# A change to a kernel

A Trainium2 kernel in raw Bass. Each change is traced through the code before it is run; then its result is given, and at the end why.

## The inputs

From the reference program:

~~~python
D_MODEL = 2048
BATCH = 1
SEQ = 256
DEPTH = 2
W_CONV = D_MODEL // 2
HEAD_DIM = 64
N_Q_HEADS = (D_MODEL // 2) // HEAD_DIM
N_KV_HEADS = N_Q_HEADS // 4
GQA_GROUP = N_Q_HEADS // N_KV_HEADS
W_ATT = N_Q_HEADS * HEAD_DIM
W_KV = N_KV_HEADS * HEAD_DIM
W_MIX = W_CONV + W_ATT
IN_SPLITS = [W_CONV, W_CONV, W_CONV, W_ATT, W_KV, W_KV, W_ATT]
W_IN = sum(IN_SPLITS)
CONV_WIDTH = 31
CONV_PAD = CONV_WIDTH // 2
WINDOW = 128
BLK = 128
NUM_BUCKETS = 32
MAX_DISTANCE = 128
PLE_DIM = 256
EPS = 1e-6
NEG = -1e30
N_MIXERS = 2
BLOCK = 128
NEG_INF = -1e30
RMS_EPS = 1e-6
FOX_HEAD_DIM = 64
FOX_HEADS = D_MODEL // FOX_HEAD_DIM
FOX_WIDTH = FOX_HEADS * FOX_HEAD_DIM
FOX_IN = 4 * FOX_WIDTH + FOX_HEADS
SWA_HEAD_DIM = 64
SWA_Q_HEADS = D_MODEL // SWA_HEAD_DIM
SWA_KV_HEADS = SWA_Q_HEADS // 8
SWA_GROUP = SWA_Q_HEADS // SWA_KV_HEADS
SWA_WINDOW = 128
SWA_WIDTH = SWA_Q_HEADS * SWA_HEAD_DIM
SWA_KV_WIDTH = SWA_KV_HEADS * SWA_HEAD_DIM
ROPE_THETA = 500000.0
def setup_inputs(seed=0):
    out = dict(first_inputs(seed))
    for name, value in second_inputs(seed + 1).items():
        if name != "x":
            out[name + "_2"] = value
    return out
def setup_inputs(seed=0):
    import zlib
    import numpy as np
    out = dict(_drawn_inputs(seed))
    spreads = {}
    factors = {'norm_g': 5.873,
     'conv_b': 4.519,
     'cln_g': 7.49,
     'cln_b': 8.0,
     'sink': 8.0,
     'pe_g': 4.456,
     'norm_g_2': 6.484,
     'swa_sinks_2': 35.066,
     'final_g_2': 7.501}
    for name, (base, spread) in spreads.items():
        noise = np.random.default_rng([zlib.crc32(name.encode()), seed]).standard_normal(out[name].shape)
        drawn = base * np.exp(spread * noise) if base else spread * noise
        out[name] = __import__('jax').numpy.asarray(drawn.astype(out[name].dtype))
    for name, factor in factors.items():
        out[name] = (out[name] * factor).astype(out[name].dtype)
    return out
~~~

## The kernel

This version passes the check below. Parts that the changes do not touch are left out, as marked.

~~~python
from contextlib import ExitStack, contextmanager
import numpy as np
import concourse.bass as bass
from concourse import mybir
F32 = mybir.dt.float32
F32R = mybir.dt.float32r
ALU = mybir.AluOpType
ACT = mybir.ActivationFunctionType
AX = mybir.AxisListType
P = 128
S = 256
D = 2048
KT = D // P
NB = S // P
CH = 512
CT = CH // P
RING = 4
PK = 2
PIECES = KT // PK
AHEAD = 3
HD = 64
GH = CH // HD
QSCALE = float(HD) ** -0.5
EPS = 1e-6
NEG = -1e30
WC = 1024
CC = WC // P
TAPS = 31
PAD = TAPS // 2
SP_ = S + 2 * PAD
# ... lines 31 to 34 left out
CM = 3 * P
FH = 32
# ... lines 37 to 39 left out
        act_step=8, att_done=8, bias_in=48, dve_step=16, gate_act=1, gemm_done=32, gemm_free=4,
        masked=1, maxed=1, mb_free=1, normed=8, o_ready=2, ob_free=1, operand_ready=1, ot_done=2,
        ot_used=1, pool_step=1, pt_done=8, s_free=8, scored=8, t_free=8, w_rounded=32, w_split=32,
        w_used=32, weights_ready=8, y_rounded=1),
    "swa": dict(
        act_step=9, att_done=8, dve_step=19, gate_act=1, gemm_done=16, gemm_free=2, keys_in=48,
# ... lines 46 to 53 left out
        self.sems, self.per = sems, per
# ... lines 55 to 57 left out
    def inc(self, name, by=1):
        self.n[name] = self.n.get(name, 0) + by
        self.latest = name
        return self.sems[name], by
    def dma(self, name):
        self.n[name] = self.n.get(name, 0) + 16
        return self.sems[name], 16
    def again(self, name, back=0):
        v = self.n.get(name, 0) - back
        if v < 1:
            raise ValueError(f"a wait for {v} {name}")
        for reg, per in self.loops:
            if per.get(name):
                v = reg * per[name] + v
        return self.sems[name], v
    def see(self, name, by=1):
        self.skip(name, by)
        return self.again(name)
    def own(self):
        return self.again(self.latest)
    def skip(self, name, by=1):
        self.n[name] = self.n.get(name, 0) + by
    @contextmanager
    def loop(self, eng, name, turns):
        before = dict(self.n)
# ... lines 83 to 96 left out
def row_to_partitions(ap, n):
    return bass.AP(tensor=ap.tensor, offset=ap.offset, ap=[[0, n]] + [list(d) for d in ap.ap])
def two_blocks(nc, x, p, norm_g, w_in, conv_w, conv_b, cln_g, cln_b, sink, rel_bias, w_out, w_pe, pe_g,
               w_pg, final_g, norm_g_2, fox_w_in_2, fox_b_f_2, fox_w_out_2, swa_w_in_2, swa_sinks_2,
               swa_w_out_2, final_g_2, ident_c, tri_c, onehot_c, band_c, masks_c, rope_c, rot_c, out):
    depth = w_in.shape[0]
    per_layer = 11 + 4 + 4 + 4
    with ExitStack() as ctx:
        def sb(name, shape, dt=F32):
            return ctx.enter_context(nc.sbuf_tensor(name, [P] + shape, dt))
        def bank(name, n=1):
            return ctx.enter_context(nc.psum_tensor(name, [P, n * CH], F32))
        stage = sb("stage", [RING, PK * CH])
        w_hi = sb("w_hi", [RING, PK * CH], F32R)
        w_lo = sb("w_lo", [RING, PK * CH], F32R)
# ... lines 112 to 122 left out
        turned = sb("turned", [CT, S])
        glu = sb("glu", [CC, SP_])
# ... lines 125 to 127 left out
        cm = sb("cm", [GH, CM])
        ident = sb("ident", [P])
        ones = sb("ones", [P])
        minus_half = sb("minus_half", [1])
        rs = sb("rs", [S + NB])
        rs2 = sb("rs2", [S + NB])
        diag = sb("diag", [NB, P])
        diag2 = sb("diag2", [NB, P])
        mean = sb("mean", [S])
        gains = sb("gains", [8, KT])
# ... lines 138 to 141 left out
        mx = sb("mx", [GH, NB])
# ... lines 143 to 145 left out
        den = sb("den", [GH, NB])
# ... lines 147 to 151 left out
        bf = cacc[0:FH, 2, P:P + 1]
        lf_rows, lf_scratch = cacc[0:FH, 6, :], cacc[0:FH, 7, :]
        nck = cacc[0:FH, 5, :]
        tri = cacc[:, 4, :]
# ... lines 156 to 161 stand in the diff
        G = [bank("g0", 2), bank("g1", 2)]
        SB = bank("scores")
        TB = bank("weights_t")
        OB = bank("att_out")
        MB = bank("misc")
        def x_bank(g, n):
            return ((G[1][:, (n // 2) * CH:(n // 2 + 1) * CH], (SB, TB)[n // 2])[g % 2])[:, (n % 2) * S:(n % 2 + 1) * S]
        rel_d = nc.dram_tensor("rel_scratch", [16, REL], F32, kind="Internal").ap()
        ck_d = nc.dram_tensor("ck_scratch", [FH, S], F32, kind="Internal").ap()
        k_d = nc.dram_tensor("k_scratch", [4, HD, S], F32, kind="Internal").ap()
        v_d = nc.dram_tensor("v_scratch", [S, 4 * HD], F32, kind="Internal").ap()
        names = """w_rounded w_split w_used gemm_free operand_ready
            dve_step act_step pool_step x_in0 x_in1 x_in2 x_in3 gains_in gains_turned gains_done x_turned consts_in consts2_in tables_in rel_ready rel_out rel_bias_done
            bias_in scored s_free maxed weights_ready pt_done t_free att_done normed ob_free mb_free
            gate_act glu_zeroed ident_in glu_done conv_act ln_sum ln_bc ln_used ln_sq ln_var ln_pow ln_scaled az_act
# ... lines 177 to 183 stand in the diff
        sems |= {f"w_loaded{i}": ctx.enter_context(nc.semaphore(f"w_loaded{i}")) for i in range(RING)}
        sems["gemm_done"] = sems["w_used"]
        for c in PER.values():
            for i in range(RING):
                c[f"w_loaded{i}"] = 16 * c["w_used"] // RING
# ... lines 189 to 198 left out
        HP = PIECES // 2
        LAYER_PIECES = 11 * PIECES + 4 + 8 * PIECES
        INORDER = tuple(range(PIECES))
        EARLY, LATE = INORDER[:6], INORDER[6:]
        block = ctx.enter_context(nc.Block())
        @block.sync
        def _(sp):
            t = Tally(sems, PER)
            piece = [0]
            def load(src):
# ... lines 209 to 214 stand in the diff
                dst = dst.rearrange("p (k n) -> p k n", k=src.shape[1])
                if len(src.shape) == 4:
                    for i in range(2):
                        sp.dma_start(dst[:, :, i * S:(i + 1) * S], src[:, :, i, :]).then_inc(*t.dma(f"w_loaded{slot}"))
                else:
                    sp.dma_start(dst, src).then_inc(*t.dma(f"w_loaded{slot}"))
            def chunk(w, col, order=INORDER, before=None):
                for n, i in enumerate(order):
                    if before and n in before:
                        before[n]()
                    load(w(PK * i, PK * i + PK, col))
# ... lines 226 to 228 left out
            def x_part(g):
                def go():
                    cols = slice(g * CH, (g + 1) * CH)
                    sp.dma_start(u[:, :].rearrange("p (b d) -> p b d", b=NB)[:, :, cols],
                                 x[0].rearrange("(b p) d -> p b d", p=P)[:, :, cols]).then_inc(*t.dma(f"x_in{g}"))
                return go
            def fetch(dst, src):
                sp.dma_start(dst, src).then_inc(*t.dma("consts_in"))
            def consts():
                L = lambda ap: ap.rearrange("l (k p) -> (l k) p", p=P)
                one = lambda ap: ap.rearrange("(k p) -> k p", p=P)
                at = depth * KT
# ... lines 241 to 261 left out
                    sp.sem_inc(sems["waited"], 1)
                    sp.wait_ge(*t.again("maxed"))
                    sp.sem_inc(sems["waited"], 1)
# ... lines 265 to 267 left out
                    sp.sem_inc(sems["waited"], 1)
# ... lines 269 to 294 left out
            def fox_attention(g):
                def fox_bias():
                    sp.wait_ge(*t.again("ck_out"))
                    sp.sem_inc(sems["waited"], 1)
                    sp.wait_ge(*t.again("maxed"))
                    sp.sem_inc(sems["waited"], 1)
                    src = ck_d.rearrange("(g c) s -> g c s", c=GH)[g]
# ... lines 302 to 321 left out
            def swa_keys(g):
                sp.wait_ge(*t.again("keys_out"))
                sp.sem_inc(sems["waited"], 1)
                sp.wait_ge(*t.again("att_done"))
                sp.sem_inc(sems["waited"], 1)
                for i in range(2):
                    sp.dma_start(kk[i * HD:(i + 1) * HD, 0, 0:S], k_d[g]).then_inc(*t.dma("keys_in"))
                sp.dma_start(v[:, :, 0:HD], v_d.rearrange("(b p) (g e) -> p g b e", p=P, e=HD)[:, g]).then_inc(*t.dma("keys_in"))
            chunk(wkv, 0)
            chunk(wq, 0)
            t.skip("keys_out", 3 * 16)
            with t.loop(sp, "swa", 3) as g:
                chunk(wg_d, g, before={7: lambda: swa_keys(g)})
                chunk(wq_d, g + 1)
# ... lines 336 to 350 stand in the diff
            return slice(g * n, (g + 1) * n) if isinstance(g, int) else bass.ds(g * n, n)
        def half(j):
            return (j % 2) * HD
        def q_of(j, b):
            return q[half(j):half(j) + HD, j // 2, b * P:(b + 1) * P]
        def score_cols(kind, b):
            if kind == "full":
                return b * S, S
            return (0, P) if b == 0 else (P, S)
        @block.tensor
# ... lines 361 to 367 stand in the diff
                for n in range(PK):
                    k = order * PK + n
                    st, end = first and n == 0, last and n == PK - 1
                    mm = None
                    c0 = n * CH
                    terms = ((w_hi, xh), (w_lo, xh), (w_hi, xl))
                    if kind in ("T", "KV"):
                        for j in range(CT if kind == "T" else 2):
                            for m, (w, xx) in enumerate(terms):
# ... lines 377 to 382 stand in the diff
                            for m, (w, xx) in enumerate(terms):
                                at = b * CH if kind == "N" else CH + b * S
                                col = c0 if kind == "N" else c0 + S
                                mm = pe.matmul(acc[:, at:at + width], xx[:, k, b * P:(b + 1) * P],
                                               w[:, slot, col:col + width],
                                               start=st and m == 0 and (kind == "N" or b == 0), stop=end and m == 2,
                                               skip_group_check=True)
                    if n == PK - 1:
                        mm.then_inc(*t.inc("w_used"))
                    if slots:
# ... lines 393 to 399 stand in the diff
                    t.skip("gemm_free")
                work = work or {}
                for n, i in enumerate(order[:pieces]):
# ... lines 403 to 409 stand in the diff
                pe.wait_ge(*t.again("gemm_free", 1))
            def stats(sums=1):
                def go():
                    pe.wait_ge(*t.see("ssq_done", 4 * sums))
                    pe.wait_ge(*t.again(misc_reader[0]))
                    for i in range(sums):
                        for b in range(NB):
                            mm = pe.matmul(MB[:, i * NB + b:i * NB + b + 1], q[:, i, b * P:(b + 1) * P], ones[:, 0:1],
                                           start=i + b == 0, stop=True, skip_group_check=True)
                    mm.then_inc(*t.inc("stat_done"))
                    t.skip("var_ready")
                    misc_reader[0] = "var_ready"
                return go
            def spread_rs(roots=(diag,)):
                def go():
                    pe.wait_ge(*t.see("rs_ready"))
                    pe.wait_ge(*t.again(misc_reader[0]))
                    for i, root in enumerate(roots):
                        mm = pe.matmul(MB[:, i * S:(i + 1) * S], ones[:, :], root[:, :, :].rearrange("p b s -> p (b s)"),
                                       start=i == 0, stop=True, skip_group_check=True)
                    mm.then_inc(*t.inc("rs_spread"))
                    t.skip("rs_taken")
                    misc_reader[0] = "rs_taken"
                return go
            def scores(kind, i, keys, extra=None):
                def go():
# ... lines 436 to 441 left out
                    for b in range(NB):
                        c, n = score_cols(kind, b)
                        for j in (2 * i, 2 * i + 1):
                            mm = pe.matmul((SB, TB)[j % 2][:, c:c + n], q_of(j, b), keys(j)[:, 0:n], start=b == 0, stop=True,
                                           skip_group_check=True)
# ... lines 447 to 454 left out
            def turn(kind, i):
                def go():
                    pe.wait_ge(*t.again("t_free"))
                    pe.wait_ge(*t.see("normed", 2))
                    for j in (2 * i, 2 * i + 1):
                        for n, (kb, qb) in enumerate(tiles(kind)):
                            c, _ = score_cols(kind, qb)
# ... lines 462 to 609 left out
            for k in range(KT):
                for m, (w, xx) in enumerate(((w_hi, A[0]), (w_lo, A[0]), (w_hi, A[1]))):
                    mm = pe.matmul(OB[0:FH, 0:S], w[:, slot, k * FH:(k + 1) * FH], xx[:, k, :],
                                   start=k == 0 and m == 0, stop=k == KT - 1 and m == 2)
            mm.then_inc(*t.inc("w_used"))
            def turn_lf():
                pe.wait_ge(*t.see("consts2_in", 16 * 5))
                pe.wait_ge(*t.see("lf_done"))
                for b in range(NB):
                    mm = pe.transpose(OB[:, S + b * FH:S + (b + 1) * FH], lf_rows[:, b * P:(b + 1) * P], ident[0:FH, 0:FH])
                mm.then_inc(*t.inc("lf_turned"))
            def running_sums():
# ... lines 622 to 627 left out
                mm = pe.matmul(OB[0:FH, S + P:2 * S], ck[:, 1, 1, :], tri[:, 0:P], start=False, stop=True,
                               skip_group_check=True)
# ... lines 630 to 643 left out
            def turn_keys():
# ... lines 645 to 649 left out
            def turn_q():
                taken()
                pe.wait_ge(*t.again("s_free"))
                pe.wait_ge(*t.again("t_free"))
# ... lines 654 to 656 left out
                pe.matmul(SB[:, :], rot, q[:, 2:4, :].rearrange("p a b -> p (a b)"), start=True, stop=True).then_inc(*t.inc("roped"))
                t.skip("rope_used")
                t.skip("s_free")
            def swa_there():
                pe.wait_ge(*t.see("q_roped"))
                pe.wait_ge(*t.see("keys_in", 48))
            swa_keys = lambda j: kk[half(j):half(j) + HD, 0, 0:S]
# ... lines 664 to 694 stand in the diff
        def g4(parity):
            return G[parity][:, :].rearrange("p (j s) -> p j s", j=CT)
        @block.vector
        def _(dve):
            t = Tally(sems, PER)
            def split():
                if not t.loops and t.n["w_split"] >= RING + TOTAL:
                    return
                slot = t.n["w_split"] % RING
                dve.wait_ge(*t.see("w_rounded"))
                dve.tensor_tensor(w_lo[:, slot, :], stage[:, slot, :], w_hi[:, slot, :].bitcast(F32), ALU.subtract).then_inc(*t.inc("w_split"))
            def chunk(hooks=None, pieces=PIECES):
                for i in range(pieces):
                    split()
                    for step in (hooks or {}).get(i, ()):
                        step()
            def evac(parity, how, pieces=PIECES):
                def go():
                    dve.wait_ge(*t.see("gemm_done", pieces))
                    dve.wait_ge(*t.again("gemm_free"))
                    how(g4(parity))
# ... lines 716 to 728 left out
                        dve.tensor_scalar(v[:, b, 0:S], g[:, 2 + b, :], rs[:, S + b:S + b + 1], None, ALU.mult).then_inc(*t.inc("gemm_free" if b else "dve_step"))
                return how
            def var():
                def go():
                    dve.wait_ge(*t.see("stat_done"))
                    dve.wait_ge(*t.own())
                    dve.tensor_scalar(rs[:, S:], MB[:, 0:NB], 1.0 / D, EPS, ALU.mult, ALU.add).then_inc(*t.inc("var_ready"))
                return go
# ... lines 737 to 741 left out
            def add_squares(g, i=0, sums=1):
# ... lines 743 to 746 left out
                    dve.tensor_tensor(s_[:, 0:2, :], s_[:, 0:2, :], s_[:, 2:4, :], ALU.add).then_inc(*t.inc("dve_step"))
# ... lines 748 to 751 left out
                        dve.tensor_tensor(s_[:, 0, :], s_[:, 0, :], s_[:, 1, :], ALU.add).then_inc(*t.inc("dve_step"))
# ... lines 753 to 756 left out
                def go():
                    for k in range(4 * g, 4 * g + 4):
                        dve.wait_ge(*t.see("x_rounded"))
                        dve.scalar_tensor_tensor(out=dst[1][:, k, :], in0=h[:, k, :], scalar=gain(k),
                                                 in1=dst[0][:, k, :].bitcast(F32), op0=ALU.mult,
                                                 op1=ALU.subtract).then_inc(*t.inc("operand_ready" if k % 4 == 3 else "dve_step"))
# ... lines 763 to 776 left out
                    dve.sem_inc(sems["waited"], 1)
# ... lines 778 to 783 left out
                def go():
                    dve.wait_ge(*t.own())
                    s8 = spread(sink_ap, 1, NB)
                    dve.tensor_tensor(top[:, :, :], mx[:, :, :], s8, ALU.max).then_inc(*t.inc("dve_step"))
                    dve.wait_ge(*t.own())
                    dve.tensor_scalar(nbias[:, :, :], top[:, :, :], -1.0, None, ALU.mult).then_inc(*t.inc("dve_step"))
                    dve.tensor_tensor(es[:, :, :], s8, top[:, :, :], ALU.subtract).then_inc(*t.inc("maxed"))
                    t.skip("pt_done", GH)
                    t.skip("weights_ready", GH)
# ... lines 793 to 798 left out
                        dve.tensor_tensor(d, d, es[:, 4 * lot:4 * lot + 4, :], ALU.add).then_inc(*t.inc("dve_step"))
# ... lines 800 to 817 left out
                def go():
                    dve.wait_ge(*t.see("y_rounded"))
                    dve.tensor_tensor(dst_lo, src, dst_hi.bitcast(F32), ALU.subtract).then_inc(*t.inc("operand_ready"))
                return go
            def x_new(g):
                def go():
                    dve.wait_ge(*t.see("x_turned"))
                    if g % 2 == 0:
                        dve.tensor_copy(h[:, 4 * g:4 * g + 4, :], g4(1)).then_inc(*t.inc("h_new"))
                    else:
                        for n, src in enumerate((SB, TB)):
                            k = 4 * g + 2 * n
                            dve.tensor_copy(h[:, k:k + 2, :], src[:, :].rearrange("p (j s) -> p j s", j=2)).then_inc(
                                *t.inc("h_new" if n else "dve_step"))
# ... lines 832 to 834 left out
                dve.tensor_copy(gains[:, depth:, :], MB[:, depth * KT:P].rearrange("p (a k) -> p a k", k=KT)).then_inc(*t.inc("dve_step"))
                dve.tensor_copy(cvec[:, :, :, :], MB[:, P:P + 3 * depth * CC].rearrange("p (a l c) -> p a l c", a=3, l=depth)).then_inc(*t.inc("dve_step"))
                dve.tensor_copy(cw[:, :, :, :], OB[:, 0:CC * depth * TAPS].rearrange("p (c l k) -> p c l k", c=CC, l=depth)).then_inc(*t.inc("vec_done"))
# ... lines 838 to 841 left out
                dve.tensor_tensor(both_gains[:, :], gains[:, 4, :], gains[:, 5, :], ALU.mult).then_inc(*t.inc("dve_step"))
# ... lines 843 to 845 left out
            XY = ((a_hi, a_lo), (b_hi, b_lo))
# ... lines 847 to 870 left out
                    def go():
                        dve.wait_ge(*t.see("gate_act"))
                        dve.wait_ge(*t.own())
                        d = glu[:, 2 * n:2 * n + 2, PAD:PAD + S]
                        dve.tensor_tensor(d, d, gate[:, 2 * (n % 2):2 * (n % 2) + 2, :], ALU.mult).then_inc(*t.inc("glu_done"))
                        dve.wait_ge(*t.own())
# ... lines 877 to 960 left out
                        dve.tensor_tensor(sq[:, 0:n, :], sq[:, 0:n, :], sq[:, n:2 * n, :], ALU.add).then_inc(*t.inc("dve_step"))
# ... lines 962 to 987 left out
                        dve.tensor_tensor(d, d, acc, ALU.add).then_inc(*t.inc("gemm_free"))
# ... lines 989 to 992 left out
                    def go():
                        dve.wait_ge(*t.own())
                        for k in range(4 * g, 4 * g + 4):
                            dve.scalar_tensor_tensor(out=ue[:, k, :], in0=ue[:, k, :], scalar=gains[:, 2 + l, k:k + 1],
                                                        in1=rs[:, 0:S], op0=ALU.mult, op1=ALU.mult).then_inc(*t.inc("dve_step"))
# ... lines 998 to 1008 left out
                    def go():
                        t.skip("gemm_done", PIECES)
                        dve.wait_ge(*t.see("gemm_free"))
                        dve.wait_ge(*t.own())
                        dve.tensor_tensor(gate[:, :, :], gate[:, :, :], ue[:, 4 * g:4 * g + 4, :], ALU.mult).then_inc(*t.inc("dve_step"))
                        dve.wait_ge(*t.own())
                        d = h[:, 4 * g:4 * g + 4, :]
                        dve.tensor_tensor(d, d, gate[:, :, :], ALU.add).then_inc(*t.inc("h_new"))
# ... lines 1017 to 1026 left out
                def go():
                    for k in range(4 * g, 4 * g + 4):
                        dve.scalar_tensor_tensor(out=h[:, k, :], in0=h[:, k, :], scalar=gains[:, 4, k:k + 1], in1=rs2[:, 0:S],
                                                 op0=ALU.mult, op1=ALU.mult).then_inc(*t.inc("dve_step"))
# ... lines 1031 to 1034 left out
                dve.tensor_scalar(rs2[:, S:], MB[:, 0:NB], 1.0 / D, EPS, ALU.mult, ALU.add).then_inc(*t.inc("dve_step"))
                dve.tensor_scalar(rs[:, S:], MB[:, NB:2 * NB], 1.0 / D, None, ALU.mult).then_inc(*t.inc("dve_step"))
# ... lines 1037 to 1039 left out
                dve.tensor_tensor(rs[:, S:], rs[:, S:], mx[:, 0, :], ALU.mult).then_inc(*t.inc("dve_step"))
                dve.wait_ge(*t.own())
                dve.tensor_scalar(rs[:, S:], rs[:, S:], EPS, None, ALU.add).then_inc(*t.inc("var_ready"))
# ... lines 1043 to 1046 left out
                dve.tensor_copy(rs2[:, 0:S], MB[:, S:2 * S]).then_inc(*t.inc("dve_step"))
# ... lines 1048 to 1055 left out
                dve.tensor_tensor(lf_rows, OB[0:FH, 0:S], rs[0:FH, 0:S], ALU.mult).then_inc(*t.inc("dve_step"))
                dve.wait_ge(*t.see("consts2_in", 16 * 5))
                dve.wait_ge(*t.own())
                dve.tensor_scalar(lf_rows, lf_rows, bf, None, ALU.add).then_inc(*t.inc("dve_step"))
# ... lines 1060 to 1062 left out
                dve.tensor_scalar(lf_rows, lf_rows, 0.0, None, ALU.min).then_inc(*t.inc("dve_step"))
# ... lines 1064 to 1066 left out
                dve.tensor_tensor(lf_rows, lf_rows, lf_scratch, ALU.subtract).then_inc(*t.inc("lf_done"))
# ... lines 1068 to 1072 left out
                dve.tensor_copy(ck[:, :, 0, :], OB[:, 0:NB * FH].rearrange("p (b h) -> p b h", b=NB)).then_inc(*t.inc("dve_step"))
# ... lines 1074 to 1085 left out
                    dve.tensor_tensor(top[:, :, :], mx[:, :, :], cq, ALU.add).then_inc(*t.inc("dve_step"))
# ... lines 1087 to 1102 left out
            def add_h2(parity, g, pieces=PIECES):
                def how(acc):
                    dve.wait_ge(*t.own())
                    d = h[:, 4 * g:4 * g + 4, :]
                    dve.tensor_tensor(d, d, acc, ALU.add).then_inc(*t.inc("gemm_free"))
                return evac(parity, how, pieces)
# ... lines 1109 to 1116 left out
            def turn_rotary(x_, n, banks, name):
                def go():
                    dve.wait_ge(*t.see("roped"))
                    dve.wait_ge(*t.own())
                    for i, src in enumerate(banks):
                        dve.tensor_tensor(turned[:, 2 * i:2 * i + 2, :], src[:, :].rearrange("p (j s) -> p j s", j=2),
                                             spread(rope[:, 1, :], 0, 2), ALU.mult).then_inc(*t.inc("s_free" if i else "rope_used"))
                    dve.tensor_tensor(x_, x_, spread(rope[:, 0, :], 0, n), ALU.mult).then_inc(*t.inc("dve_step"))
                    dve.wait_ge(*t.own())
                    dve.tensor_tensor(x_, x_, turned[:, 0:n, :], ALU.add).then_inc(*t.inc(name))
# ... lines 1127 to 1132 left out
            def swa_sinks(g):
                return sinks[:, bass.ds(g * GH + depth * 16, GH)]
            chunk()
            chunk({2: [var()], 3: [take_rs, evac(0, keys_values())],
                   6: [turn_rotary(kk[:, 0, :].rearrange("p (j s) -> p j s", j=2), 2, (MB,), "keys_roped")]})
            with t.loop(dve, "swa", 3) as g:
                chunk(swa_scores())
                with_sink(swa_sinks(g))()
                chunk({0: [evac(0, scaled(gate[:, :, :]))], 1: [norms("swa", 0)], 2: [norms("swa", 1)]})
                gated()
                low_of(gate[:, :, :], B[0][:, bass.ds(g * CT, CT), :], B[1][:, bass.ds(g * CT, CT), :])()
            chunk(swa_scores())
# ... lines 1145 to 1166 stand in the diff
            def fetch(dst, src, name):
                act.dma_start(dst, src).then_inc(*t.dma(name))
            def rounded():
                if not t.loops and t.n.get("w_rounded", 0) >= TOTAL:
                    return
                slot = t.n.get("w_rounded", 0) % RING
                n = t.n.get("w_rounded", 0)
                parts = 2 if n < depth * LAYER_PIECES and n % LAYER_PIECES < 4 * PIECES else 1
                act.wait_ge(*t.see(f"w_loaded{slot}", 16 * parts))
                t.skip("w_used")
                act.wait_ge(*t.again("w_used", RING))
                act.copy(w_hi[:, slot, :], stage[:, slot, :]).then_inc(*t.inc("w_rounded"))
            def chunk(hooks=None, pieces=PIECES):
                for i in range(pieces):
                    rounded()
                    for step in (hooks or {}).get(i, ()):
                        step()
            def f_(out, in_, func, name="act_step", **kw):
                return act.activation(out, in_, func, **kw).then_inc(*t.inc(name))
            def high(dst, g, gain):
                def go():
                    for k in range(4 * g, 4 * g + 4):
                        f_(dst[0][:, k, :], h[:, k, :], ACT.Copy, "x_rounded", scale=gain(k))
                return go
            def square(g, src, first=True):
                def go():
                    act.wait_ge(*t.again("ssq_done", 1))
                    f_((gate, turned)[g % 2][:, :, :], src[:, 4 * g:4 * g + 4, :], ACT.Square, "sq_done")
                    t.skip("ssq_done")
                return go
            def two_squares(g):
                def go():
                    for i in range(2):
                        act.wait_ge(*t.again("ssq_done", 1))
                        for n in range(4):
                            k = 4 * g + n
                            f_((gate, turned)[i][:, n, :], h[:, k, :], ACT.Square, "sq_done" if n == 3 else "act_step",
                               scale=gains[:, 4, k:k + 1] if i else 1.0)
                        t.skip("ssq_done")
# ... lines 1206 to 1208 left out
            XY = ((a_hi, a_lo), (b_hi, b_lo))
# ... lines 1210 to 1225 left out
                def go():
                    for j in heads_:
                        act.wait_ge(*t.see("pt_done"))
                        act.copy(pt[:, j % 2, 0:n], (TB, SB)[j % 2][:, 0:n]).then_inc(*t.inc("t_free"))
                return go
            def gate_silu(chunks):
                def go():
                    act.wait_ge(*t.see("gemm_free", chunks))
                    f_(gate[:, :, :], gate[:, :, :], ACT.Silu, "gate_act")
                return go
            def high_of(src, dst, event, n=1):
                def go():
                    act.wait_ge(*t.see(event, n))
                    act.copy(dst, src).then_inc(*t.inc("y_rounded"))
# ... lines 1240 to 1266 left out
                    def go():
                        act.wait_ge(*t.see("gemm_free"))
                        d = gate[:, 2 * (n % 2):2 * (n % 2) + 2, :]
                        f_(d, d, ACT.Sigmoid, "gate_act")
# ... lines 1271 to 1279 left out
                    def go():
                        act.wait_ge(*t.see("gemm_free"))
                        f_(z[s], z[s], ACT.Silu, "az_act")
                    return go
                def ln_squares(s):
                    def go():
                        act.wait_ge(*t.see("ln_centred"))
                        f_(glu[:, 4 * s:4 * s + 4, PAD:PAD + S], cacc[:, 4 * s:4 * s + 4, :], ACT.Square, "ln_sq")
                    return go
                def conv_silu(s):
                    def go():
                        act.wait_ge(*t.see("ln_scaled"))
                        for c in range(4 * s, 4 * s + 4):
                            f_(cacc[:, c, :], cacc[:, c, :], ACT.Silu, "conv_act" if c % 4 == 3 else "act_step",
                               scale=cvec[:, 1, l, c:c + 1], bias=cvec[:, 2, l, c:c + 1])
                    return go
                def take_e(c):
                    def go():
                        act.wait_ge(*t.see("gemm_done"))
                        act.wait_ge(*t.again("gemm_free"))
                        act.copy(ue[:, 4 * c:4 * c + 4, :], g4((p1, p0)[c % 2])).then_inc(*t.inc("gemm_free"))
# ... lines 1301 to 1328 left out
                    def go():
                        act.wait_ge(*t.see("gemm_done", PIECES))
                        act.wait_ge(*t.again("gemm_free"))
                        act.wait_ge(*t.again("ssq_done"))
                        act.wait_ge(*t.own())
                        f_(gate[:, :, :], src, ACT.Sigmoid, "gemm_free")
# ... lines 1335 to 1346 left out
            A, B = XY if depth % 2 == 0 else XY[::-1]
# ... lines 1348 to 1374 left out
            for g in range(4):
                def added():
                    act.wait_ge(*t.see("gemm_free"))
                steps = [added, high(A, g, gain_of(6)), square(g, h)]
                if g < 3:
                    chunk({0: steps})
                else:
                    for step in steps:
                        step()
            def keys_out():
                act.wait_ge(*t.see("gemm_free"))
                fetch(v_d.rearrange("(b s) d -> s b d", s=P), v[:, :, 0:S], "keys_out")
                act.wait_ge(*t.see("keys_roped"))
# ... lines 1388 to 1394 stand in the diff
                chunk({0: [exps("swa", (0, 1, 2, 3))], 1: [exps("swa", (4, 5, 6, 7))], 3: [copy_turned("swa", (0, 1))],
                       4: [copy_turned("swa", (2, 3))], 5: [copy_turned("swa", (4, 5))], 6: [copy_turned("swa", (6, 7))],
                       7: [gate_silu(2)]})
                high_of(gate[:, :, :], B[0][:, bass.ds(g * CT, CT), :], "mb_free")()
            chunk()
            chunk({0: [exps("swa", (0, 1, 2, 3))], 1: [exps("swa", (4, 5, 6, 7))],
# ... lines 1401 to 1419 stand in the diff
            w = P // len(PRIMED)
            for i, (name, n) in enumerate(PRIMED.items()):
                end = P if name == "ones_set" else (i + 1) * w
                pool.memset(ones[:, i * w:end], 1.0).then_inc(sems[name], n)
            pool.memset(minus_half[:, :], -0.5).then_inc(*t.inc("pool_step"))
            pool.wait_ge(*t.own())
            def inverse_root(x_, diagonal, event, name):
                pool.wait_ge(*t.see(event))
                pool.tensor_tensor(x_, x_, spread(minus_half[:, 0], 0, NB), ALU.pow).then_inc(*t.inc("pool_step"))
                pool.wait_ge(*t.own())
                pool.tensor_tensor(diagonal, spread(ident[:, :], 0, NB), spread(x_, 1, P), ALU.mult).then_inc(*t.inc(name))
            pool.memset(glu[:, :, :], 0.0).then_inc(*t.inc("glu_zeroed"))
# ... lines 1432 to 1435 left out
            pool.wait_ge(*t.see("var_ready"))
            for x_ in (rs2[:, S:], rs[:, S:]):
                pool.tensor_tensor(x_, x_, spread(minus_half[:, 0], 0, NB), ALU.pow).then_inc(*t.inc("pool_step"))
            pool.wait_ge(*t.own())
            pool.tensor_tensor(rs[:, S:], rs[:, S:], rs2[:, S:], ALU.mult).then_inc(*t.inc("pool_step"))
            pool.tensor_tensor(diag2[:, :, :], spread(ident[:, :], 0, NB), spread(rs2[:, S:], 1, P), ALU.mult).then_inc(*t.inc("pool_step"))
            pool.wait_ge(*t.own())
            pool.tensor_tensor(diag[:, :, :], spread(ident[:, :], 0, NB), spread(rs[:, S:], 1, P), ALU.mult).then_inc(*t.inc("rs_ready"))
            t.skip("bias_in", depth * 32)
            with t.loop(pool, "fox", 4):
                pool.wait_ge(*t.see("bias_in", 48))
                d = cm[:, :, :].rearrange("p h (a k) -> p h a k", k=P)
# ... lines 1448 to 1455 stand in the diff
def shape_constants():
    f32 = np.float32
    buckets, half, exact, far = 32, 16, 8, 128
    n_ = np.arange(P)
    ident = np.eye(P, dtype=f32)
# ... lines 1461 to 1484 left out
    return dict(ident=ident, tri=tri, onehot=onehot, band=band, masks=masks, rope=rope, rot=rot)
# ... lines 1486 to 1498 left out
~~~

## The check

Each version is built for the chip and then run in the instruction-level simulator with its race detector on. The run must end, and the outputs must be finite and agree with the reference within bounds. A version can fail by a data race, a semaphore race, a deadlock, NaN or inf, wrong values, a read of memory that it has not written, or a refusal by the build. The simulator fills memory that was never written with NaN and refuses most reads of bytes that still belong to an earlier tile. The race detector takes semaphore waits and drains, with what follows from them, as order. Queue order serves between TensorE's matmuls and transposes, except in the row-tile case below; on another engine it does not order a compute instruction's write after an earlier compute instruction's read, whatever the distance. It also counts as data races, when nothing orders them, two engines on one PSUM bank and 32-partition quadrant, reads included; two matmuls from different row tiles of one tiling mode into one bank and quadrant; and two Pool instructions in which different Q7 cores both read or both write the same 16 partitions, the cores being counted from each operand's start partition. A wait on an engine's compute instruction covers its earlier compute instructions. Most reads of SBUF or PSUM bytes last written under another tensor's name are refused, padding included.

## Change 1, to the kernel above

~~~diff
--- before.py
+++ after.py
@@ -156,6 +156,8 @@
         onehot, relt, band = kk[0:32, 0, :], kk[0:16, 1, :], v[0:16, 0, :]
         relb = v[0:32, 1, 0:16]
         z = [b[:, :, :].rearrange("p a (j s) -> p (a j) s", s=S) for b in (v, kk)]
+        ROW = [b[:, :, :].rearrange("p a s -> p (a s)")[:, 0:D] for b in (glu, cm)]
+        row_gain = h[:, :, :].rearrange("p k s -> p (k s)")[:, 0:D]
         vec_rows = cacc[:, 0, 0:P]
         cvec_rows = cacc[0:3 * depth * CC, 1, 0:P]
         conv_rows = cacc[0:depth * TAPS, 2:6, :].rearrange("p a b -> p (a b)")
@@ -177,7 +179,7 @@
             sq_done ssq_done stat_done var_ready rs_ready rs_spread rs_taken ln_spread p_in p_turned p_split h_new e_ready
             keys_ready keys_swapped keys_out keys_in sig_ready
             f_done f_used lf_step lf_turned lf_by_token lf_ln cum_done cum_used ck_ready ck_out roped rope_used q_ready
-            out_turned out_scaled out_done out_copied q_roped ones_set vec_turned vec_done lf_done
+            out_scaled out_done rows_turned rows_copied row_new row_sq row_half row_done gain_in q_roped ones_set vec_turned vec_done lf_done
             x_rounded y_rounded p_rounded masked ln_centred conv_gated keys_roped waited""".split()
         names = list(dict.fromkeys(names))
         sems = {n: ctx.enter_context(nc.semaphore(n)) for n in names}
@@ -209,6 +211,7 @@
                 slot = piece[0] % RING
                 piece[0] += 1
                 t.skip("w_split")
+                t.skip("w_used")
                 sp.wait_ge(*t.again("w_split", RING))
                 sp.sem_inc(sems["waited"], 1)
                 dst = stage[:, slot, 0:int(np.prod(src.shape[1:]))]
@@ -336,15 +339,21 @@
                 t.skip("att_done", GH)
             chunk(wg, 3, before={7: lambda: swa_keys(3)})
             so = lambda a, b, c: sout[:, a:b, c * CH:(c + 1) * CH]
+            def gain_rows():
+                sp.wait_ge(*t.again("w_used", 9))
+                sp.sem_inc(sems["waited"], 1)
+                sp.dma_start(row_gain, row_to_partitions(final_g_2, P)).then_inc(*t.dma("gain_in"))
             for order in (EARLY, LATE):
                 for c in range(2):
-                    chunk(so, c, order)
+                    chunk(so, c, order, before={3: gain_rows} if c and order is EARLY else None)
             for c in range(2, 4):
                 chunk(so, c)
             for b in range(NB):
-                sp.wait_ge(*t.see("out_scaled"))
-                sp.sem_inc(sems["waited"], 1)
-                sp.dma_start(out[0, b * P:(b + 1) * P, :], u[:, b * D:(b + 1) * D]).then_inc(*t.dma("out_done"))
+                for at, end in ((0, CH), (CH, 3 * CH)):
+                    sp.wait_ge(*t.see("out_scaled"))
+                    sp.sem_inc(sems["waited"], 1)
+                    sp.dma_start(out[0, b * P:(b + 1) * P, at:end], ROW[b][:, at:end]).then_inc(*t.dma("out_done"))
+            t.skip("out_done", 16 * NB)
             sp.wait_ge(*t.again("out_done"))
             sp.sem_inc(sems["waited"], 1)
         def part(g, n):
@@ -361,7 +370,7 @@
         def _(pe):
             t = Tally(sems, PER)
             piece = [0]
-            def gemm_piece(kind, acc, xh, xl, i, order, first, last, slots):
+            def gemm_piece(kind, acc, xh, xl, i, order, first, last, slots, halves=False):
                 slot = piece[0] % RING
                 piece[0] += 1
                 pe.wait_ge(*t.see("w_split"))
@@ -377,6 +386,8 @@
                                 mm = pe.matmul(acc[:, j * S:(j + 1) * S], w[:, slot, c0 + j * P:c0 + (j + 1) * P],
                                                xx[:, k, :], start=st and m == 0 and j % 2 == 0, stop=end and m == 2,
                                                skip_group_check=True)
+                    if halves:
+                        continue
                     if kind in ("N", "KV"):
                         width = CH if kind == "N" else S
                         for b in range(NB):
@@ -393,7 +404,16 @@
                         s = slots.pop(0)
                         for step in s:
                             step()
-            def chunk(kind, x_, parity, work=None, ready=False, order=INORDER, pieces=PIECES, begin=True, end=True):
+                if halves:
+                    for b in range(NB):
+                        for n in range(PK):
+                            k = order * PK + n
+                            for m, (w, xx) in enumerate(((w_hi, xh), (w_lo, xh), (w_hi, xl))):
+                                mm = pe.matmul(acc[:, b * CH:(b + 1) * CH], xx[:, k, b * P:(b + 1) * P],
+                                               w[:, slot, n * CH:(n + 1) * CH], start=False, stop=n == PK - 1 and m == 2,
+                                               skip_group_check=True)
+                        mm.then_inc(*t.inc("w_used" if b else "row_half"))
+            def chunk(kind, x_, parity, work=None, ready=False, order=INORDER, pieces=PIECES, begin=True, end=True, halves=False):
                 xh, xl = x_
                 if begin:
                     pe.wait_ge(*t.again("gemm_free", 1))
@@ -403,7 +423,7 @@
                     if ready and n % 2 == 0:
                         pe.wait_ge(*t.see("operand_ready"))
                     gemm_piece(kind, G[parity][:, :], xh, xl, n, i, begin and n == 0, end and n == pieces - 1,
-                               [work.get(2 * n, ()), work.get(2 * n + 1, ())])
+                               [work.get(2 * n, ()), work.get(2 * n + 1, ())], halves and n == pieces - 1)
             XY = ((a_hi, a_lo), (b_hi, b_lo))
             misc_reader = ["vec_done"]
             def taken():
@@ -664,31 +684,33 @@
             swa_values = lambda j, kb: v[:, kb, 0:HD]
             def swa_scores(at):
                 return score_slots("causal", swa_keys, at, 2, swa_there)
-            chunk("KV", A, 0, ready=True)
-            chunk("T", A, 1, work={2: [stats()], 6: [spread_rs()], 10: [turn_keys]})
+            def turn_rows(g):
+                def go():
+                    if g:
+                        pe.wait_ge(*t.see("rows_copied"))
+                    else:
+                        pe.wait_ge(*t.again("s_free"))
+                        pe.wait_ge(*t.again("t_free"))
+                    for b, dst in enumerate((SB, TB)):
+                        for n in range(4):
+                            mm = pe.transpose(dst[:, n * P:(n + 1) * P], h[:, 4 * g + n, b * P:(b + 1) * P], ident[:, :])
+                    mm.then_inc(*t.inc("rows_turned"))
+                return go
+            def rows_there():
+                pe.wait_ge(*t.see("rows_copied"))
+            chunk("KV", A, 0, ready=True, work={3 + 4 * g: [turn_rows(g)] for g in range(4)})
+            chunk("T", A, 1, work={2: [rows_there, stats()], 6: [spread_rs()], 10: [turn_keys]})
             with t.loop(pe, "swa", 3):
                 chunk("T", A, 0, work={4: [turn_q]} | swa_scores(8))
                 chunk("T", A, 1, work=heads("causal", swa_values, 6))
             chunk("T", A, 0, work={4: [turn_q]} | swa_scores(8))
             work = heads("causal", swa_values, 5)
-            chunk("T", B, 1, ready=True, order=EARLY, pieces=6, end=False, work=work)
-            chunk("T", B, 0, order=EARLY, pieces=6, end=False, work={k - 12: s for k, s in work.items()})
-            chunk("T", B, 1, ready=True, order=LATE, pieces=2, begin=False)
-            chunk("T", B, 0, order=LATE, pieces=2, begin=False)
-            for c in range(2, 4):
-                chunk("T", B, (c + 1) % 2)
-            pe.wait_ge(*t.again("gemm_free"))
-            for c in range(4):
-                if c == 3:
-                    stats()()
-                pe.wait_ge(*t.see("h_new"))
-                if c >= 2:
-                    pe.wait_ge(*t.see("out_copied"))
-                for b in range(NB):
-                    for n in range(4):
-                        mm = pe.transpose(G[c % 2][:, b * CH + n * P:b * CH + (n + 1) * P],
-                                          h[:, 4 * c + n, b * P:(b + 1) * P], ident[:, :])
-                mm.then_inc(*t.inc("out_turned"))
+            chunk("N", B, 1, ready=True, order=EARLY, pieces=6, end=False, work=work)
+            chunk("N", B, 0, order=EARLY, pieces=6, end=False, work={k - 12: s for k, s in work.items()})
+            chunk("N", B, 1, ready=True, order=LATE, pieces=2, begin=False)
+            chunk("N", B, 0, order=LATE, pieces=2, begin=False)
+            chunk("N", B, 1)
+            chunk("N", B, 0, halves=True)
         TOTAL = depth * 156 + 1 + 4 * 32 + 32 + 16 + 3 * 16 + 8 + 32
         uw = u[:, :].rearrange("p (h c) -> p h c", h=GH)
         ue = u[:, :].rearrange("p (k s) -> p k s", k=KT)
@@ -1145,22 +1167,51 @@
             with_sink(swa_sinks(3))()
             chunk({0: [evac(0, scaled(gate[:, :, :]))], 1: [norms("swa", 0)], 2: [norms("swa", 1)],
                    7: [gated, low_of(gate[:, :, :], B[0][:, 12:16, :], B[1][:, 12:16, :])]})
-            def final_gain(g):
-                def go():
-                    for k in range(4 * g, 4 * g + 4):
-                        dve.tensor_scalar(h[:, k, :], h[:, k, :], gains[:, 7, k:k + 1], None, ALU.mult).then_inc(*t.inc("h_new" if k % 4 == 3 else "dve_step"))
-                return go
-            chunk({6: [add_h2(1, 0, 14)]})
-            chunk({0: [add_h2(0, 1, 2)], 1: [add_squares(0)], 2: [final_gain(0)], 3: [add_squares(1)], 4: [final_gain(1)]})
-            chunk({0: [add_h2(1, 2)], 2: [add_squares(2)], 3: [final_gain(2)]})
-            for step in (add_h2(0, 3), add_squares(3), final_gain(3)):
-                step()
-            var()()
-            dve.wait_ge(*t.see("rs_ready"))
-            dve.wait_ge(*t.see("out_copied", 4))
-            for b in range(NB):
-                d = u[:, b * D:(b + 1) * D]
-                dve.tensor_scalar(d, d, rs[:, S + b:S + b + 1], None, ALU.mult).then_inc(*t.inc("out_scaled"))
+            def row_add(parity, c, blocks=range(NB), pieces=PIECES, event="gemm_done"):
+                def go():
+                    for b in blocks:
+                        if b == blocks[0]:
+                            dve.wait_ge(*t.see(event, pieces))
+                        d = ROW[b][:, c * CH:(c + 1) * CH]
+                        dve.tensor_tensor(d, d, G[parity][:, b * CH:(b + 1) * CH], ALU.add).then_inc(*t.inc("gemm_free" if b else "row_new"))
+                return go
+            def row_times(c, blocks=range(NB), event="dve_step"):
+                def go():
+                    for b in blocks:
+                        d = ROW[b][:, c * CH:(c + 1) * CH]
+                        dve.tensor_tensor(d, d, row_gain[:, c * CH:(c + 1) * CH], ALU.mult).then_inc(*t.inc(event))
+                return go
+            def squared(n=NB):
+                dve.wait_ge(*t.see("row_sq", n))
+            def gain_there():
+                dve.wait_ge(*t.see("gain_in", 16))
+            def part_var():
+                for i in (0, 2):
+                    dve.tensor_tensor(mx[:, 0, :], den[:, 1, :] if i == 0 else mx[:, 0, :], den[:, i, :], ALU.add).then_inc(*t.inc("dve_step"))
+                    dve.wait_ge(*t.own())
+                dve.tensor_scalar(mx[:, 0, :], mx[:, 0, :], 1.0 / D, EPS, ALU.mult, ALU.add).then_inc(*t.inc("dve_step"))
+            def row_var(b):
+                squared(1)
+                dve.wait_ge(*t.own())
+                dve.scalar_tensor_tensor(out=rs[:, S + b:S + b + 1], in0=den[:, 3, b:b + 1], scalar=1.0 / D, in1=mx[:, 0, b:b + 1],
+                                         op0=ALU.mult, op1=ALU.add).then_inc(*t.inc("var_ready"))
+            def row_scale(b):
+                dve.wait_ge(*t.see("rs_ready"))
+                dve.wait_ge(*t.own())
+                for at, end in ((0, CH), (CH, 3 * CH)):
+                    d = ROW[b][:, at:end]
+                    dve.tensor_scalar(d, d, rs[:, S + b:S + b + 1], None, ALU.mult).then_inc(*t.inc("out_scaled"))
+            chunk({6: [row_add(1, 0, pieces=14)]})
+            chunk({0: [row_add(0, 1, pieces=2)], 2: [squared, gain_there, row_times(0)], 4: [squared, row_times(1)]})
+            chunk({0: [row_add(1, 2)], 2: [squared, row_times(2)], 3: [part_var]})
+            row_add(0, 3, (0,), 1, "row_half")()
+            row_var(0)
+            row_add(0, 3, (1,))()
+            row_times(3, (0,), "row_done")()
+            row_var(1)
+            row_scale(0)
+            row_times(3, (1,), "row_done")()
+            row_scale(1)
         @block.scalar
         def _(act):
             t = Tally(sems, PER)
@@ -1388,7 +1439,13 @@
                 for i in range(2):
                     fetch(k_d.rearrange("(j i) e s -> i e j s", i=2)[i],
                           kk[i * HD:(i + 1) * HD, 0, :].rearrange("p (j s) -> p j s", j=2), "keys_out")
-            chunk()
+            def copy_rows(g):
+                def go():
+                    act.wait_ge(*t.see("rows_turned"))
+                    for b, src in enumerate((SB, TB)):
+                        act.copy(ROW[b][:, g * CH:(g + 1) * CH], src[:, :]).then_inc(*t.inc("rows_copied" if b else "act_step"))
+                return go
+            chunk({2 * g + 1: [copy_rows(g)] for g in range(4)})
             chunk({7: [keys_out]})
             with t.loop(act, "swa", 3) as g:
                 chunk()
@@ -1401,19 +1458,25 @@
                    3: [copy_turned("swa", (0, 1))], 4: [copy_turned("swa", (2, 3))],
                    5: [copy_turned("swa", (4, 5)), gate_silu(2)],
                    6: [copy_turned("swa", (6, 7))], 7: [high_of(gate[:, :, :], B[0][:, 12:16, :], "mb_free")]})
-            def h_square(g):
-                def go():
-                    act.wait_ge(*t.see("gemm_free"))
-                    square(g, h)()
+            def row_square(c):
+                def go():
+                    for b in range(NB):
+                        act.wait_ge(*t.see("gemm_free" if b else "row_new"))
+                        act.wait_ge(*t.own())
+                        f_(turned[:, 2 * b:2 * b + 2, :].rearrange("p a s -> p (a s)"), ROW[b][:, c * CH:(c + 1) * CH],
+                           ACT.Square, "row_sq", accum_out=den[:, c, b:b + 1])
                 return go
             chunk()
-            chunk({0: [h_square(0)], 1: [h_square(1)]})
-            chunk({0: [h_square(2)]})
-            h_square(3)()
-            for c in range(4):
-                act.wait_ge(*t.see("out_turned"))
-                act.copy(u[:, :].rearrange("p (b d) -> p b d", b=NB)[:, :, c * CH:(c + 1) * CH],
-                            G[c % 2][:, :].rearrange("p (b d) -> p b d", b=NB)).then_inc(*t.inc("out_copied"))
+            chunk({0: [row_square(0)], 1: [row_square(1)]})
+            chunk({0: [row_square(2)]})
+            row_square(3)()
+            for b in range(NB):
+                act.wait_ge(*t.see("rs_ready"))
+                act.wait_ge(*t.see("row_done"))
+                d = ROW[b][:, 3 * CH:]
+                act.activation(d, d, ACT.Copy, scale=rs[:, S + b:S + b + 1]).then_inc(*t.inc("act_step"))
+                act.wait_ge(*t.own())
+                act.dma_start(out[0, b * P:(b + 1) * P, 3 * CH:], d).then_inc(*t.dma("out_done"))
         @block.gpsimd
         def _(pool):
             t = Tally(sems, PER)
@@ -1448,8 +1511,10 @@
                 edge = masks[:, P:2 * P]
                 for n in (0, 2):
                     pool.tensor_tensor(d[:, :, n, :], d[:, :, n, :], spread(edge, 0, GH), ALU.add).then_inc(*t.inc("masked" if n else "pool_step"))
-            for _ in range(2):
-                inverse_root(rs[:, S:], diag[:, :, :], "var_ready", "rs_ready")
+            inverse_root(rs[:, S:], diag[:, :, :], "var_ready", "rs_ready")
+            for b in range(NB):
+                pool.wait_ge(*t.see("var_ready"))
+                pool.tensor_tensor(rs[:, S + b:S + b + 1], rs[:, S + b:S + b + 1], minus_half[:, :], ALU.pow).then_inc(*t.inc("rs_ready"))
 _INS = ["x", "p", "norm_g", "w_in", "conv_w", "conv_b", "cln_g", "cln_b", "sink", "rel_bias", "w_out", "w_pe", "pe_g",
         "w_pg", "final_g", "norm_g_2", "fox_w_in_2", "fox_b_f_2", "fox_w_out_2", "swa_w_in_2", "swa_sinks_2",
         "swa_w_out_2", "final_g_2"]
~~~

### Trace

1. Hunks in order.
 - Views: `ROW` over `glu` (8×286 = 2288 fp32) and `cm` (8×384 = 3072), 2048 used of each; `row_gain` over the first 2048 of `h`.
 - Names: `out_turned`/`out_copied` go; `rows_turned rows_copied row_new row_sq row_half row_done gain_in` come.
 - SP `load`: one `w_used` skip per piece.
 - SP tail: `gain_rows`, then four output DMAs, and `out_done` skips 32.
 - PE: `halves` path in `gemm_piece`; `turn_rows` into SB/TB; out projection becomes kind "N"; the final transposes go.
 - DVE: `row_add`, `row_times`, `part_var`, `row_var`, `row_scale`.
 - ACT: `copy_rows`, `row_square`, scaling and DMA of the last 512 columns.
 - Pool: one `inverse_root`, then two single-column `pow`s.

2. `turn_rows(g)` sits at slots 3, 7, 11, 15, that is, after the second half of KV pieces 1, 3, 5, 7. Does `h` group g exist by then? `ready and n % 2 == 0` sees `operand_ready` at pieces 0, 2, 4, 6, one per group. That increment comes from DVE after it read finished `h` group g. Piece 1 has group 0; piece 7 has group 3. `h` is not normalised in place (rs is applied at evacuation), so the rows hold the plain residual. Closed.

3. Are SB and TB free, and freed again? The first trip waits `again("s_free")` and `again("t_free")`, covering the fox readers. Trips 1 to 3 each see one `rows_copied`; `rows_there` sees the fourth. ACT increments it four times, on the TB copy after the SB copy. Each bank takes four 128-column transposes, 2 KiB exactly. `turn_q` comes later than `rows_there`. No ACT read meets a PE write in one bank.

4. Could PE and ACT stall on each other? ACT copies at hooks 1, 3, 5, 7 of its KV chunk. With a lead of 3 pieces it has then rounded KV piece 4 for g=0, which needs `w_used` of piece 0. PE raises `w_used` before the piece's slot 1 work runs. For g=3, ACT has rounded piece 10, needing piece 6; PE's piece 7 needs only `rows_copied` 3. No cycle.

5. `ROW` bytes: ACT writes all four 512-column groups under the names `glu` and `cm` before DVE reads. DVE's first `row_add` waits `gemm_done`, which PE reaches after seeing `rows_copied` four times. Printed uses of `cm` stop with fox and of `glu` with the conv layers; whether an unprinted swa line uses either cannot be seen.

6. `gain_rows` overwrites `h`. It runs before the load of out piece 6+3 = 9, so `again("w_used", 9)` names the last piece of `chunk(wg, 3)`. Does that hang? Piece 8 was loaded after `w_split` of piece 4, whose rounding needed `w_used` of piece 0, so the wait is already implied. PE's transposes precede it; the ACT and DVE reads of `h` precede `operand_ready` and `ssq_done`, which PE saw. DVE reads the gain after `gain_there`.

7. Kind "N": each b writes `acc[:, b*CH:...]`, one bank, `start` on m=0 of the first piece. LATE chunks have `begin=False`, so they accumulate. Parities 1, 0, 1, 0 match DVE. DVE counts 14, 2, 8, then 8: total 32, equal to the pieces.

8. `halves`: at piece 7 of c=3 both n are skipped in the loop, and then b=0 runs six matmuls and raises `row_half`; b=1 runs six and raises `w_used`. DVE reads bank 0 of G[0] while PE writes bank 1: different banks. `w_used` still rises once per piece.

9. Row arithmetic on c=0: `row_new`, `gemm_free`, then ACT squares with `accum_out=den[:, c, b]`, each after `own()`, so reuse of `turned` is ordered. DVE's `squared` waits 2 `row_sq`, after which `row_times(0)` rewrites the row; this also orders DVE's own add first. Is the square taken before the gain? Yes for every c. `part_var` sums den 1+0, then 2, with `own()` between, and applies 1/D and EPS. `row_var` adds den 3 over D after `squared(1)` and `own()`. The arithmetic is an RMS.

10. Tail cycle: `row_add` b=0, ACT square b=0, `row_var(0)`, `row_add` b=1, `row_times` b=0, then `row_var(1)` waits for ACT's b=1 square, which needs only `gemm_free`. It proceeds. Pool answers `var_ready` twice with columns S+0 and S+1, separate bytes; DVE's two `row_scale`s see `rs_ready` twice. DVE scales columns 0 to 1535, ACT the rest.

11. `act.wait_ge(*t.see("rs_ready"))` on ACT: is its tally right? `see` adds one to this engine's own count. No printed ACT line counted `rs_ready` before, and `row_done` of b alone does not order Pool's `pow` for that b. If ACT's count were still 0, the wait would be for 1, long since met, and ACT's read of `rs[:, S+b]` would race Pool. DVE's count, right in the passing code, also comes from unprinted lines, and most of ACT's earlier lines are left out. The printed lines do not decide this. The diff does insert skips where SP newly follows `w_used` and `out_done`.

12. Output: SP's four DMAs follow `out_scaled` in DVE's order. ACT waits `own()` before its DMA. `out_done` totals 64 + 32 = 96 on both sides. Operands are legal: Pool touches SBUF only, and the fp32 transposes go to PSUM as before.

13. Weighing: every printed order closes. The riskiest new access is ACT's read of `rs[:, S+b]`, closed by `act.wait_ge(*t.see("rs_ready"))` provided ACT's count is current; failing that, a data race would be met. The forecast leans to a pass, with that doubt standing.

Verdict before the run: it passes the check (chance of passing: 57 in 100).

### Result

The version failed with a data race.

~~~text
RaceCondition: Single-core race (core 0)
READ(rs) without proper synchronization with prior op WRITE(rs) which is Pool instruction #48, but this READ is only synchronized with Pool instructions through #47.
Prior Instruction I-20668 :  PL TensorTensor wait:S[var_ready]>=7 out=[dt.float32@rs_set+256:[[258, 128], [1, 1]]] in=[dt.float32@rs_set+256:[[258, 128], [1, 1]], dt.float32@minus_half_set:[[1, 128], [1, 1]]] op=AluOpType.pow  update:S[rs_ready]++1
Current Instruction I-20591 : ACT Activation wait:S[row_done]>=1 out=[dt.float32@glu_set+1536:[[2288, 128], [1, 512]]] in=[dt.float32@glu_set+1536:[[2288, 128], [1, 512]], 0, dt.float32@rs_set+256:[[258, 128], [1, 1]], 0] func=ActivationFunctionType.Copy  update:S[act_step]++1
~~~

## Trying a fix

Step 11's doubt is the fault: ACT's read `I-20591` of `rs+256`, behind `row_done` 1, reaches only Pool #47, while `pow` `I-20668` is #48. ACT's `rs_ready` tally is likely short. DVE's `out_scaled` increments 1 and 3 follow the proper `rs_ready` waits, and their counts are printed.

~~~diff
--- before.py
+++ after.py
@@ -1472,5 +1472,6 @@
             row_square(3)()
             for b in range(NB):
-                act.wait_ge(*t.see("rs_ready"))
+                act.wait_ge(*t.see("out_scaled"))
+                t.skip("out_scaled")
                 act.wait_ge(*t.see("row_done"))
                 d = ROW[b][:, 3 * CH:]
~~~

ACT now waits for `out_scaled` 1 and 3, each raised by the first `tensor_scalar` of `row_scale(b)`, after DVE's `rs_ready` wait. Both `pow` writes are thereby covered. DVE needs nothing from ACT after the last `row_sq`, so no cycle forms. The columns scaled by the two engines are disjoint. DVE's own `rs_ready` count rests on left-out lines, though it served the passing version; a later fault at the output DMAs could still show. Chance of passing: 88 in 100.

The patched version passed the check.

The run confirms that ordering ACT's read after DVE's wait closes the race; the patched version was not run on a chip. The patch adds more order than needed: ACT's scaling of each block's last 512 columns no longer overlaps DVE's first `tensor_scalar` of that block. The try called ACT's tally likely short; the first run's message settles it. `I-20668` raises `rs_ready`, and the detector takes a wait as order, so a wait for the value it raises would have synchronised the read with Pool #48. The value ACT did wait for rests on left-out lines. The count behind DVE's wait also rests on such lines, but the pass bears it out: a short one would leave DVE's own read of `rs` unordered after the `pow`.

## Why change 1 failed

The rule comes from the code: `see` adds one to the calling engine's own tally and waits for that total, so a right count on DVE gives ACT nothing. ACT's `see("rs_ready")` waited for less than the value that the `pow` of block 0 raises, and so did not order the read after it. Before the change ACT had no such read at the tail: DVE alone scaled the rows by `rs[:, S + b:S + b + 1]`, behind its own `rs_ready` wait.

A chip is exposed too. The Trainium skill's architecture overview says engines run in parallel and synchronise only through semaphores, so ACT could scale by the variance before its root is taken. How often that happens was not measured.

The trace in hindsight. Step 11 asked the right question and named the race, then wrote "The printed lines do not decide this" and left it open; step 13 then leaned to a pass.

It had noted that "No printed ACT line counted `rs_ready` before". The diff gives ACT its first printed `see("rs_ready")` with no skip. SP gets `t.skip("w_used")` where it newly follows that semaphore, and `t.skip("out_done", 16 * NB)` because ACT now raises `out_done` too. Step 11 was wrong that SP newly follows `out_done`: SP raised it and waited for it before the change. Pool raised `rs_ready` earlier, in `inverse_root` and in the two-root block, and PE's `spread_rs` and DVE's old tail consume it. The case for a short count was therefore the stronger one.

Step 10 checked only that the increments reach DVE; DVE's tally says nothing about ACT's. Step 13's "closed by ... provided ACT's count is current" closed nothing.

The recounts in steps 6, 7 and 12 hold.

To carry over. When a change makes an engine wait on a semaphore that others already use, with per-engine tallies, work out the value its first new `see` yields, and check that the engine's own tally up to there (its earlier `see` and `skip` calls, its own increments and any starting count) counts every increment before the one it needs.
